# A change to a kernel

A Trainium2 kernel in Tile for eight cores. Each change is traced through the code before it is run; then its result is given, and at the end why.

## The inputs

From the reference program:

~~~python
D_MODEL = 1024
BATCH = 1
SEQ = 512
DEPTH = 1
N_HEADS = 8
N_KV = 2
GQ = N_HEADS // N_KV
HD = 64
Q_WIDTH = N_HEADS * HD
KV_WIDTH = N_KV * HD
WINDOW = 128
BLK = 128
N_FGROUPS = 4
FG_DIM = 128
F_WIDTH = N_FGROUPS * FG_DIM
N_BUCKETS = 32
MAX_DIST = 128
D_FF = 2816
EPS = 1e-6
NEG = -1e30
IN_WIDTH = Q_WIDTH + 2 * KV_WIDTH + F_WIDTH + 2 * D_MODEL
kernel_name = "hybrid_window_gqa_fnet_gated_macaron"
_drawn_inputs = setup_float32
def setup_float32(seed: int = 0) -> dict:
    key = jax.random.key(0)
    ks = jax.random.split(key, 20)
    f32 = jnp.float32
    def w(k, shape, fan_in):
        return jax.random.normal(k, shape, f32) * (fan_in ** -0.5)
    def gain(k, shape):
        return 1.0 + 0.02 * jax.random.normal(k, shape, f32)
    return {
        "x": jax.random.normal(ks[0], (BATCH, SEQ, D_MODEL), f32),
        "g_ffn1": gain(ks[1], (DEPTH, D_MODEL)),
        "w_up1": w(ks[2], (DEPTH, D_MODEL, 2 * D_FF), D_MODEL),
        "w_down1": w(ks[3], (DEPTH, D_FF, D_MODEL), D_FF),
        "g_mix": gain(ks[4], (DEPTH, D_MODEL)),
        "w_in": w(ks[5], (DEPTH, D_MODEL, IN_WIDTH), D_MODEL),
        "b_gate": 0.01 * jax.random.normal(ks[6], (DEPTH, 2 * D_MODEL), f32),
        "sink": 0.5 * jax.random.normal(ks[7], (DEPTH, N_HEADS), f32),
        "rel_bias": 0.5 * jax.random.normal(ks[8], (N_BUCKETS, N_HEADS), f32),
        "w_branch_a": w(ks[9], (DEPTH, Q_WIDTH, D_MODEL), Q_WIDTH),
        "w_branch_b": w(ks[10], (DEPTH, F_WIDTH, D_MODEL), F_WIDTH),
        "w_out": w(ks[11], (DEPTH, D_MODEL, D_MODEL), D_MODEL),
        "g_ffn2": gain(ks[12], (DEPTH, D_MODEL)),
        "w_up2": w(ks[13], (DEPTH, D_MODEL, 2 * D_FF), D_MODEL),
        "w_down2": w(ks[14], (DEPTH, D_FF, D_MODEL), D_FF),
        "g_final": gain(ks[15], (D_MODEL,)),
    }
def setup_float32(seed=0):
    import zlib
    import numpy as np
    out = dict(_drawn_inputs(seed))
    spreads = {}
    factors = {'g_ffn1': 6.11,
     'g_mix': 7.208,
     'b_gate': 64.0,
     'sink': 8.0,
     'g_ffn2': 7.717,
     'g_final': 8.168}
    for name, (base, spread) in spreads.items():
        noise = np.random.default_rng([zlib.crc32(name.encode()), seed]).standard_normal(out[name].shape)
        drawn = base * np.exp(spread * noise) if base else spread * noise
        out[name] = __import__('jax').numpy.asarray(drawn.astype(out[name].dtype))
    for name, factor in factors.items():
        out[name] = (out[name] * factor).astype(out[name].dtype)
    return out
def setup_inputs():
    return {k: jnp.asarray(v).astype(jnp.bfloat16) for k, v in setup_float32(0).items()}
~~~

## The kernel

This version passes the check below.

~~~python
import numpy as np
import ml_dtypes
import concourse.bass as bass
import concourse.tile as tile
from concourse import mybir
BF = mybir.dt.bfloat16
F32 = mybir.dt.float32
F16 = mybir.dt.float16
I32 = mybir.dt.int32
MAGIC = float(0x5F204000)
RS_R1, RS_B, RS_C0, RS_C3 = 2.0172807434242364, -1.3375883791519332, 1.765450589203098, -0.6877953664671215
ACT = mybir.ActivationFunctionType
ALU = mybir.AluOpType
AX = mybir.AxisListType
ENG = mybir.EngineType
ALL = ("core_a", "core_b", "hbm")
EPS = 1e-6
HID = 352
UPW = 2 * HID
ACTN = {(-1, 0), (-1, 1), (-1, 2), (-1, 3), (0, 2), (0, 3), (2, 1), (2, 2)}
def input_shard_spec():
    return {
        "w_down1": (None, ALL, None),
        "w_down2": (None, ALL, None),
        "w_branch_a": (None, None, ALL),
        "w_branch_b": (None, None, ALL),
        "w_out": (None, ALL, None),
    }
def _constants():
    p = np.arange(128)
    ident = np.eye(128)
    ones = np.full((128, 128), 1.0 / 1024)
    sel = (p[:, None] % 16 == np.arange(16)[None, :]).astype(np.float64)
    ang = 2 * np.pi * np.outer(p, p) / 128
    one = np.ones((128, 64))
    epsr = np.zeros((128, 128))
    epsr[0] = np.float32(EPS).astype(ml_dtypes.bfloat16).astype(np.float64)
    epsr[1] = EPS - epsr[0]
    cst = np.concatenate([ident, ones, 0.5 * sel, epsr, one, np.cos(ang), np.sin(ang), ident[::-1]], axis=1)
    s = np.arange(512)
    k1 = np.arange(257)
    k2 = np.arange(1, 256)
    a1 = 2 * np.pi * (np.outer(s, k1) % 512) / 512
    a2 = 2 * np.pi * (np.outer(s, k2) % 512) / 512
    dft = np.concatenate([np.cos(a1), np.sin(a2)], axis=1) / 256.0
    dft = dft.reshape(4, 128, 512).transpose(1, 0, 2).reshape(128, 2048)
    rel = np.arange(512) - 255
    n = np.abs(rel)
    half, max_exact = 16, 8
    n_safe = np.maximum(n, 1).astype(np.float32)
    large = max_exact + (np.log(n_safe / max_exact) / np.log(128 / max_exact) * (half - max_exact)).astype(np.int32)
    large = np.minimum(large, half - 1)
    bucket = (rel > 0).astype(np.int32) * half + np.where(n < max_exact, n, large)
    onehot = np.zeros((33, 512))
    for i in range(512):
        if n[i] <= 128:
            onehot[bucket[i], i] = 1.0
        else:
            onehot[32, i] = -1e30
    bf = lambda a: np.ascontiguousarray(a.astype(np.float32)).astype(ml_dtypes.bfloat16)
    return bf(cst), bf(dft), bf(onehot)
def kernel(tc, ins, outs):
    nc = tc.nc
    out = outs[0]
    cst_np, dft_np, oh_np = _constants()
    cst_d = nc.inline_tensor(cst_np, name="cst_tab")
    dft_d = nc.inline_tensor(dft_np, name="dft_tab")
    oh_d = nc.inline_tensor(oh_np, name="oh_tab")
    sync, act, dve, pe, pool = nc.sync, nc.scalar, nc.vector, nc.tensor, nc.gpsimd
    pid = sync.partition_id()
    from contextlib import ExitStack
    with ExitStack() as es:
        sb = es.enter_context(tc.sbuf_pool(name="sb", bufs=1))
        wk = es.enter_context(tc.sbuf_pool(name="wk", bufs=2))
        dr = es.enter_context(tc.tile_pool(name="dr", bufs=1, space=bass.MemoryType.DRAM))
        psA = es.enter_context(tc.psum_pool(name="psA", bufs=4))
        psD = es.enter_context(tc.psum_pool(name="psD", bufs=2))
        psS = es.enter_context(tc.psum_pool(name="psS", bufs=2))
        def mm_tile():
            return psA.tile([128, 512], F32, name="mm")
        def dn_tile():
            return psD.tile([128, 512], F32, name="dn")
        def sm_tile():
            return psS.tile([128, 512], F32, name="sm")
        xloc = sb.tile([64, 1024], BF, name="xloc")
        cst = sb.tile([128, 464], BF, name="cst")
        trg = sb.tile([128, 384], BF, name="trg")
        ident, ones = cst[:, 0:128], cst[:, 128:256]
        sel50, epsr, one = cst[:, 256:272], cst[0:2, 272:400], cst[0:2, 400:464]
        cosd, sind = trg[:, 0:128], trg[:, 128:256]
        g1b = sb.tile([8, 128], BF, name="g1b")
        gb = sb.tile([24, 128], BF, name="gb")
        gbg = sb.tile([2, 128], BF, name="gbg")
        wu = [sb.tile([128, 8 * UPW + 32], BF, name=f"wu{l}") for l in range(2)]
        wd = [sb.tile([128, 3, 1024], BF, name=f"wd{l}") for l in range(2)]
        wqk = sb.tile([128, 8, 128], BF, name="wqk")
        wvf = sb.tile([128, 8, 128], BF, name="wvf")
        wg = sb.tile([128, 2, 8, 128], BF, name="wg")
        wba = sb.tile([64, 8, 128], BF, name="wba")
        wbb = sb.tile([128, 4, 128], BF, name="wbb")
        wo = sb.tile([128, 1024], BF, name="wo")
        dft = sb.tile([128, 4, 512], BF, name="dft")
        oh = sb.tile([33, 512], BF, name="oh")
        rb = sb.tile([33, 1], BF, name="rb")
        skb = sb.tile([1, 1], BF, name="skb")
        scr = dr.tile([1, 512], BF, name="scr")
        bias = sb.tile([128, 384], BF, name="bias")
        brev = sb.tile([128, 384], BF, name="brev")
        w_in = ins["w_in"][0]
        def UPIECE(l, k, i, gated=False):
            v = wu[l][:, 0 : 8 * UPW].rearrange("p (c k f) -> p c k f", c=8, k=2)
            src = ins["w_up1" if l == 0 else "w_up2"][0].rearrange("(c p) (k f) -> p c k f", p=128, k=2)
            sl = slice(4 * i, 4 * i + 4)
            if gated:
                gate(v[0:1, 4 * i, k, 0:1])
            sync.dma_start(out=v[:, sl, k], in_=src[:, sl, k, bass.ds(pid * HID, HID)])
        def load_down(l, w):
            sync.dma_start(out=wd[l][:, 0:2, :], in_=w[0, 0:256].rearrange("(c p) f -> p c f", p=128))
            sync.dma_start(out=wd[l][0:96, 2, :], in_=w[0, 256:352])
        def load_in(dst, start, n):
            sync.dma_start(out=dst, in_=w_in[:, bass.ds(start, n)].rearrange("(c p) f -> p c f", p=128))
        def gate(t):
            dve.memset(t, 0.0)
        act.dma_start(out=cst[:], in_=cst_d[:, 0:464])
        act.dma_start(out=g1b[:], in_=ins["g_ffn1"][0].rearrange("(c p) -> c p", p=128))
        xr = ins["x"][0].rearrange("(j r) d -> j r d", j=4)
        sync.dma_start(out=xloc[:], in_=xr[:, bass.ds(pid * 16, 16), :])
        UPIECE(0, 0, 0)
        UPIECE(0, 0, 1)
        UPIECE(0, 1, 0)
        def SMALL():
            for i, g in enumerate(("g_mix", "g_ffn2", "g_final")):
                src = ins[g][0] if len(ins[g].shape) == 2 else ins[g][:]
                sync.dma_start(out=gb[8 * i : 8 * i + 8, :], in_=src.rearrange("(c p) -> c p", p=128))
            bg = ins["b_gate"][0].rearrange("(k r p) -> k r p", k=2, p=128)
            sync.dma_start(out=gbg[:], in_=bg[:, bass.ds(pid, 1), :].rearrange("k r p -> (k r) p"))
            sync.dma_start(out=rb[0:32, :], in_=ins["rel_bias"][:, bass.ds(pid, 1)])
            sync.dma_start(out=skb[:], in_=ins["sink"][:, bass.ds(pid, 1)])
            sync.dma_start(out=oh[:], in_=oh_d[:, :])
        def LOADS1():
            gate(wd[0][0:1, 0, 0:1])
            load_down(0, ins["w_down1"])
            sync.dma_start(out=trg[:], in_=cst_d[:, 464:848])
            sync.dma_start(out=wbb[:], in_=ins["w_branch_b"][0].rearrange("(c p) f -> p c f", p=128))
            SMALL()
            load_in(wqk[:, :, 0:64], pid * 64, 64)
            load_in(wqk[:, :, 64:128], (pid // 4) * 64 + 512, 64)
            load_in(wvf[:, :, 0:64], (pid // 4) * 64 + 640, 64)
            load_in(wvf[:, :, 64:128], pid * 64 + 768, 64)
            for h in range(2):
                sync.dma_start(out=dft[:, 2 * h : 2 * h + 2].rearrange("p c k -> p (c k)"), in_=dft_d[:, 1024 * h : 1024 * h + 1024])
        def GPIECE(k, h):
            gate(wg[0:1, k, 4 * h, 0:1])
            start = pid * 128 + (1280 + 1024 * k)
            src = w_in[:, bass.ds(start, 128)].rearrange("(c p) f -> p c f", p=128)
            sync.dma_start(out=wg[:, k, 4 * h : 4 * h + 4], in_=src[:, 4 * h : 4 * h + 4])
        def APIECE():
            gate(wba[0:1, 0, 0:1])
            sync.dma_start(out=wba[:], in_=ins["w_branch_a"][0].rearrange("(c p) f -> p c f", p=64))
        def OPIECE():
            gate(wo[0:1, 0:1])
            sync.dma_start(out=wo[:], in_=ins["w_out"][0])
        def WPIECE(h):
            w = ins["w_down2"]
            gate(wd[1][0:1, h, 0:1])
            n = 96 if h == 2 else 128
            sync.dma_start(out=wd[1][0:n, h, :], in_=w[0, h * 128 : h * 128 + n])
        hsrc = [[sb.tile([128, 128], F16, name=f"hs{s}{j}") for j in range(4)] for s in range(3)]
        hall = [[sb.tile([128, 8, 8, 16], F16, name=f"ha{s}{j}") for j in range(4)] for s in range(3)]
        rc = [[sb.tile([128, 1024], BF, name=f"rc{s}{j}") for j in range(4)] for s in range(3)]
        rt = sb.tile([128, 512], BF, name="rt")
        rtall = sb.tile([128, 8, 512], BF, name="rtall")
        ot = [sb.tile([64, 128], BF, name=f"ot{n}") for n in range(4)]
        otall = [sb.tile([64, 8, 128], BF, name=f"oa{n}") for n in range(4)]
        yall = [sb.tile([128, 1024], BF, name=f"yall{j}") for j in range(4)]
        shared = [t[:] for s in range(3) for t in hall[s] + rc[s]] + [rtall[:]] + [t[:] for t in otall] + [t[:] for t in yall]
        cc = es.enter_context(tc.collective(replica_groups=[list(range(8))], shared_outs=shared, sems=37))
        semi = iter(cc.sems)
        def gather(dst, src, pat, dst_ap=None):
            s = next(semi)
            dst_ap = dst[:] if dst_ap is None else dst_ap
            n = cc.remote_dma_broadcast_einops(dst_ap, src, remote_sem=s, repeat=pat)
            cc.wait_inc(s, n, acquire=[dst_ap])
        def gatherh(dst, src):
            gather(dst, src[:], "R p f -> S p R f", dst_ap=dst[:].rearrange("p r c q -> p r (c q)"))
        def scatter(dst, src):
            s = next(semi)
            n = cc.remote_dma_broadcast_einops(dst[:], src[:], remote_sem=s, rearrange="R (S q) f -> S (R q) f")
            cc.wait_inc(s, n, acquire=[dst[:]])
        es.enter_context(tc.manual_schedule(engines={ENG.PE, ENG.Activation, ENG.DVE, ENG.Pool, ENG.SP}))
        gT = sb.tile([128, 34], F32, name="gT")
        xT = sb.tile([128, 8, 64], F32, name="xT")
        dve.memset(wu[0][:, 8 * UPW :], 0.0)
        dve.memset(wu[1][:, 8 * UPW :], 0.0)
        dve.memset(rb[32:33, :], 1.0)
        warm = sb.tile([128, 512], BF, name="warm")
        dve.memset(warm[:], 0.0)
        zr = sb.tile([128, 32], BF, name="zr")
        zx = sb.tile([64, 32], BF, name="zx")
        ssel = sb.tile([128, 4, 32], F32, name="ssel")
        gfin = sb.tile([128, 256], BF, name="gfin")
        yTs = [sb.tile([128, 8, 32], BF, name=f"yT{j}") for j in range(3)]
        for zt in [zr[:], zx[32:64, :], ssel[:], gfin[:]] + [t[:] for t in yTs]:
            dve.memset(zt, 0.0)
        dum = sb.tile([1, 2], F32, name="dum")
        dve.memset(dum[:], 1.0)
        def rsq(m, n, nm):
            r = wk.tile([128, n], F32, name=nm)
            act.activation(r[:], m, ACT.Abs_reciprocal_sqrt, scale=RS_C3 * RS_C3)
            return r
        def RSQLOAD():
            act.activation(dum[:, 1:2], dum[:, 0:1], ACT.Abs_reciprocal_sqrt)
        def SILULOAD():
            act.activation(dum[:, 1:2], dum[:, 0:1], ACT.Silu)
        def EXPLOAD():
            act.activation(dum[:, 1:2], dum[:, 0:1], ACT.Exp)
        def rsqrt(m, n, nm):
            y = wk.tile([128, n], F32, name=nm + "y")
            t = wk.tile([128, n], F32, name=nm + "t")
            q = wk.tile([128, n], F32, name=nm + "q")
            dve.tensor_scalar(y[:].bitcast(I32), m.bitcast(I32), -0.5, MAGIC, op0=ALU.mult, op1=ALU.add)
            dve.tensor_tensor(t[:], y[:], y[:], op=ALU.mult)
            dve.tensor_tensor(t[:], t[:], m, op=ALU.mult)
            dve.scalar_tensor_tensor(q[:], t[:], RS_B, t[:], op0=ALU.add, op1=ALU.mult)
            dve.scalar_tensor_tensor(y[:], t[:], RS_R1, y[:], op0=ALU.subtract, op1=ALU.mult)
            dve.scalar_tensor_tensor(y[:], q[:], RS_C0, y[:], op0=ALU.add, op1=ALU.mult)
            return y
        def warmup(n, w=512):
            junk = sm_tile()
            for _ in range(n):
                pe.matmul(junk[:, 0:w], lhsT=warm[:, 0:128], rhs=warm[:, 0:w], start=True, stop=True)
        RSQLOAD()
        warmup(6)
        t = sm_tile()
        pe.matmul(t[:, 0:8], lhsT=g1b[:], rhs=ident[0:8, 0:8], start=True, stop=True)
        act.activation(gT[:, 0:8], t[:, 0:8], ACT.Copy, scale=RS_C3)
        x0 = sm_tile()
        for c in range(8):
            pe.matmul(x0[:, c * 16 : c * 16 + 16], lhsT=xloc[0:16, c * 128 : c * 128 + 128], rhs=ident[0:16, 0:16], start=True, stop=True)
        x0v = x0[:, 0:128].rearrange("p (c t) -> p c t", c=8)
        sq00 = sb.tile([128, 8, 16], BF, name="sq00")
        act.activation(sq00[:], x0v, ACT.Square)
        xp = mm_tile()
        for c in range(8):
            pe.matmul(xp[:, c * 64 : c * 64 + 64], lhsT=xloc[:, c * 128 : c * 128 + 128], rhs=ident[0:64, 0:64], start=True, stop=True)
        xpv = xp[:].rearrange("p (c t) -> p c t", c=8)
        ss0 = sm_tile()
        pe.matmul(ss0[:, 0:16], lhsT=epsr, rhs=one[:, 0:16], start=True, stop=False)
        for c in range(8):
            pe.matmul(ss0[:, 0:16], lhsT=ones, rhs=sq00[:, c, :], start=False, stop=(c == 7))
        rs0 = rsq(ss0[:, 0:16], 16, "rn")
        sq0 = sb.tile([128, 8, 64], BF, name="sq0")
        act.activation(sq0[:], xpv, ACT.Square)
        g8 = gT[:, 0:8].unsqueeze(2)
        gx00 = sb.tile([128, 8, 16], F32, name="gx00")
        dve.tensor_tensor(gx00[:], x0v, g8.to_broadcast([128, 8, 16]), op=ALU.mult)
        def hmul(dst, gx, rsb, s, j):
            if (s, j) in ACTN:
                dve.scalar_tensor_tensor(dst, gx, -1.0, rsb, op0=ALU.mult, op1=ALU.mult)
            else:
                dve.tensor_tensor(dst, gx, rsb, op=ALU.mult)
        def hput(j, gx, rs):
            hmul(hsrc[0][j][:].rearrange("p (c q) -> p c q", c=8), gx, rs.unsqueeze(1).to_broadcast([128, 8, 16]), -1, j)
            gatherh(hall[0][j], hsrc[0][j])
        hput(0, gx00[:], rs0[:])
        UPIECE(0, 1, 1, gated=True)
        ssp = sm_tile()
        pe.matmul(ssp[:, 0:64], lhsT=epsr, rhs=one, start=True, stop=False)
        for c in range(8):
            pe.matmul(ssp[:, 0:64], lhsT=ones, rhs=sq0[:, c, :], start=False, stop=(c == 7))
        rsr = rsq(ssp[:, 0:64], 64, "r0")
        act.activation(xT[:], xpv, ACT.Copy)
        SILULOAD()
        gx0 = sb.tile([128, 8, 64], F32, name="gx0")
        dve.tensor_tensor(gx0[:], xpv, g8.to_broadcast([128, 8, 64]), op=ALU.mult)
        warmup(4)
        for j in range(1, 4):
            hput(j, gx0[:, :, 16 * j : 16 * j + 16], rsr[:, 16 * j : 16 * j + 16])
        LOADS1()
        xres = [[xT[:, :, 16 * j : 16 * j + 16] for j in range(4)]]
        for s in range(3):
            xres.append([sb.tile([128, 8, 16], F32, name=f"xr{s}{j}")[:] for j in range(4)])
        hid = {}
        gu = {}
        def upmm(l, j, base):
            ha = hall[0 if l == 0 else 2][j]
            t = mm_tile()
            for h in range(3):
                for c in range(8):
                    o = c * UPW + base + h * 128
                    pe.matmul(t[:, h * 128 : h * 128 + 128], lhsT=wu[l][:, o : o + 128], rhs=ha[:, :, c, :], start=(c == 0), stop=(c == 7))
            return t
        def UPA(l, j):
            g = upmm(l, j, 0)
            a = wk.tile([128, 384], F32, name="ag")
            act.activation(a[:], g[:, 0:384], ACT.Silu)
            gu[l, j] = a
        def UPB(l, j):
            a = gu[l, j]
            u = upmm(l, j, HID)
            hd = wk.tile([128, 3, 128], BF, name="hd")
            dve.tensor_tensor(hd[:].rearrange("p h t -> p (h t)"), a[:], u[:, 0:384], op=ALU.mult)
            hid[l, j] = hd
        def evac_rs(s, j, tiles):
            pd = wk.tile([128, 1024], BF, name="pd")
            if s == 1 and j > 0:
                act.activation(pd[:, 0:512], tiles[0][:], ACT.Copy)
            else:
                dve.tensor_copy(pd[:, 0:512], tiles[0][:])
            act.activation(pd[:, 512:1024], tiles[1][:], ACT.Copy)
            scatter(rc[s][j], pd)
        def DOWN(l, j):
            hd = hid[l, j]
            tiles = []
            for half in range(2):
                t = dn_tile()
                for h in range(3):
                    k = 96 if h == 2 else 128
                    pe.matmul(t[:], lhsT=hd[0:k, h, :], rhs=wd[l][0:k, h, half * 512 : half * 512 + 512], start=(h == 0), stop=(h == 2))
                tiles.append(t)
            evac_rs(0 if l == 0 else 2, j, tiles)
        st = {}
        def SUM(s, j):
            t = sm_tile()
            for c in range(8):
                pe.matmul(t[:, c * 16 : c * 16 + 16], lhsT=rc[s][j][:, c * 128 : c * 128 + 128], rhs=sel50, start=True, stop=True)
            x1 = xres[s + 1][j]
            dve.tensor_tensor(x1, t[:, 0:128].rearrange("p (c q) -> p c q", c=8), xres[s][j], op=ALU.add)
            sq = wk.tile([128, 128], BF, name="sq")
            act.activation(sq[:].rearrange("p (c q) -> p c q", c=8), x1, ACT.Square)
            gx = wk.tile([128, 8, 16], F32, name="gx")
            gcol = gT[:, 8 * (s + 1) : 8 * (s + 1) + 8]
            dve.tensor_tensor(gx[:], x1, gcol.unsqueeze(2).to_broadcast([128, 8, 16]), op=ALU.mult)
            st[s, j] = (sq, gx)
        def NORMA(s, j):
            sq, gx = st[s, j]
            t = sm_tile()
            pe.matmul(t[:, 0:16], lhsT=epsr, rhs=one[:, 0:16], start=True, stop=False)
            for c in range(8):
                pe.matmul(t[:, 0:16], lhsT=ones, rhs=sq[:, c * 16 : c * 16 + 16], start=False, stop=(c == 7))
            st["r", s, j] = (rsq if (s, j) in ACTN else rsqrt)(t[:, 0:16], 16, "rn")
        def NORMB(s, j):
            rs, gx = st["r", s, j], st[s, j][1]
            rsb = rs[:].unsqueeze(1).to_broadcast([128, 8, 16])
            if s < 2:
                hmul(hsrc[s + 1][j][:].rearrange("p (c q) -> p c q", c=8), gx[:], rsb, s, j)
                gatherh(hall[s + 1][j], hsrc[s + 1][j])
            else:
                yT = yTs[j]
                hmul(yT[:, :, 0:16], gx[:], rsb, s, j)
                st["y", j] = yT
        def NORM(s, j):
            NORMA(s, j)
            NORMB(s, j)
        def TOKTAB():
            dve.tensor_copy(zr[:, 0:16], sel50)
            dve.tensor_copy(zx[32:64, 0:16], ident[32:64, 48:64])
            gf = ins["g_final"][:]
            for g in range(4):
                dve.tensor_scalar(ssel[:, g, 0:16], sel50, 1.0 / 512, None, op0=ALU.mult)
                sync.dma_start(out=gfin[32 * g : 32 * g + 16, :], in_=bass.AP(gf.tensor, gf.offset + 256 * g, [[0, 16], [1, 256]]))
        def DOWNL():
            hd = hid[1, 3]
            pd = wk.tile([128, 1024], BF, name="pd")
            for a, n, t in ((0, 512, dn_tile()), (512, 256, dn_tile()), (768, 256, mm_tile())):
                for h in range(3):
                    k = 96 if h == 2 else 128
                    pe.matmul(t[:, 0:n], lhsT=hd[0:k, h, :], rhs=wd[1][0:k, h, a : a + n], start=(h == 0), stop=(h == 2))
                if a == 512:
                    act.activation(pd[:, a : a + n], t[:, 0:n], ACT.Copy)
                else:
                    dve.tensor_copy(pd[:, a : a + n], t[:, 0:n])
                if a != 512:
                    sl = slice(0, 512) if a == 0 else slice(512, 1024)
                    scatter(rc[2][3][:, sl], pd[:, sl])
        def TOK(k):
            if k == 0:
                at["tok"] = mm_tile()
            t = at["tok"]
            src, z, r = (xloc, zx, slice(32, 64)) if k == 0 else (rc[k - 1][3], zr, slice(0, 128))
            for g in range(4):
                pe.matmul(t[32 * g : 32 * g + 32, 0:256], lhsT=z[r], rhs=src[r, 256 * g : 256 * g + 256], start=(k == 0), stop=(k == 3))
        def put(j, y):
            sm, n = next(semi), 0
            for g in range(4):
                n += cc.remote_dma_broadcast_einops(yall[j][:, 256 * g : 256 * g + 256], y[32 * g : 32 * g + 16, :], remote_sem=sm, repeat="R q f -> S (R q) f")
            cc.wait_inc(sm, n, acquire=[yall[j][:]])
            sync.dma_start(out=out[0, 128 * j : 128 * j + 128, :], in_=yall[j][:])
        def TOKN():
            t = at["tok"][:, 0:256]
            jk = sb.tile([128, 256], BF, name="tokj")
            ssq = sb.tile([128, 1], F32, name="tokss")
            act.activation(jk[:], t, ACT.Square, accum_out=ssq[:])
            m = sm_tile()
            pe.matmul(m[:, 0:1], lhsT=epsr, rhs=one[:, 0:1], start=True, stop=False)
            pe.matmul(m[:, 0:1], lhsT=ssel[:].rearrange("p g q -> p (g q)"), rhs=ssq[:], start=False, stop=True)
            ri = sb.tile([128, 1], F32, name="tokri")
            act.activation(ri[:], m[:, 0:1], ACT.Abs_reciprocal_sqrt)
            y = sb.tile([128, 256], BF, name="toky")
            dve.scalar_tensor_tensor(y[:], t, ri[:], gfin[:], op0=ALU.mult, op1=ALU.mult)
            put(3, y)
        def FIN(j):
            yT = st["y", j]
            yq = wk.tile([128, 256], BF, name="yq")
            t = dn_tile()
            for i in range(2):
                for g in range(4):
                    pe.matmul(t[32 * g : 32 * g + 32, 128 * i : 128 * i + 128], lhsT=yT[:, 2 * g + i, :], rhs=ident, start=True, stop=True)
            dve.tensor_copy(yq[:], t[:, 0:256])
            put(j, yq)
        qT = sb.tile([64, 512], F16, name="qT")
        kT = sb.tile([64, 512], F16, name="kT")
        vf = sb.tile([128, 4, 128], BF, name="vf")
        at = {}
        ga = sb.tile([128, 2, 512], F32, name="ga")
        def ZQ(j):
            ha = hall[1][j]
            t = mm_tile()
            for c in range(8):
                pe.matmul(t[:, 0:128], lhsT=wqk[:, c, :], rhs=ha[:, :, c, :], start=(c == 0), stop=(c == 7))
            sl = slice(128 * j, 128 * j + 128)
            act.activation(qT[:, sl], t[0:64, 0:128], ACT.Copy, scale=0.125)
            act.activation(kT[:, sl], t[64:128, 0:128], ACT.Copy)
        def ZF(j):
            ha = hall[1][j]
            t = mm_tile()
            for c in range(8):
                pe.matmul(t[:, 0:128], lhsT=wvf[:, c, :], rhs=ha[:, :, c, :], start=(c == 0), stop=(c == 7))
            vt = wk.tile([128, 128], BF, name="vft")
            act.activation(vt[:], t[:, 0:128], ACT.Copy)
            at["vt", j] = vt
        def ZV(j):
            t = mm_tile()
            pe.matmul(t[:, 0:128], lhsT=at["vt", j][:], rhs=ident, start=True, stop=True)
            act.activation(vf[:, j, :], t[:, 0:128], ACT.Copy)
        def ZG(j, ks=(0, 1)):
            ha = hall[1][j]
            for k in ks:
                t = mm_tile()
                for c in range(8):
                    pe.matmul(t[:, k * 128 : k * 128 + 128], lhsT=wg[:, k, c, :], rhs=ha[:, :, c, :], start=(c == 0), stop=(c == 7))
                act.activation(ga[:, k, 128 * j : 128 * j + 128], t[:, k * 128 : k * 128 + 128], ACT.Tanh, bias=gT[:, 32 + k : 33 + k], scale=0.5)
        scs = [sb.tile([128, 385], F32, name=f"sc{n}") for n in range(4)]
        pps = [sb.tile([128, 385], BF, name=f"pp{n}") for n in range(4)]
        dgs = [sb.tile([128, 128], BF, name=f"dg{n}") for n in range(4)]
        pts = [sb.tile([128, 384], BF, name=f"pt{n}") for n in range(4)]
        dens = sb.tile([128, 4], F32, name="dens")
        def rng(n):
            lo, hi = max(n - 1, 0), min(n + 2, 4)
            return lo, hi, (hi - lo) * 128, (lo - (n - 1)) * 128
        def SCA(n):
            lo, hi, w, b0 = rng(n)
            t = mm_tile()
            pe.matmul(t[:, 0:w], lhsT=qT[:, n * 128 : n * 128 + 128], rhs=kT[:, lo * 128 : hi * 128], start=True, stop=True)
            sc = scs[n]
            mx = sb.tile([128, 1], F32, name=f"mx{n}")
            dve.tensor_tensor_reduce(sc[:, 1 : 1 + w], t[:, 0:w], bias[:, b0 : b0 + w], scale=1.0, scalar=sc[:, 0:1], op0=ALU.add, op1=ALU.max, accum_out=mx[:])
            nm = sb.tile([128, 1], F32, name=f"nm{n}")
            dve.tensor_scalar(nm[:], mx[:], -1.0, None, op0=ALU.mult)
            at["nm", n] = nm
        def SCB(n):
            lo, hi, w, b0 = rng(n)
            act.activation(pps[n][:, 0 : 1 + w], scs[n][:, 0 : 1 + w], ACT.Exp, bias=at["nm", n][:], accum_out=dens[:, n : n + 1])
        def SC2(n):
            rd = wk.tile([128, 1], F32, name="rd")
            dve.reciprocal(rd[:], dens[:, n : n + 1])
            dve.tensor_scalar(dgs[n][:], ident, rd[:], None, op0=ALU.mult)
        def PVT(n):
            lo, hi, w, b0 = rng(n)
            t = mm_tile()
            for i in range(hi - lo):
                pe.matmul(t[:, i * 128 : i * 128 + 128], lhsT=pps[n][:, 1 + i * 128 : 129 + i * 128], rhs=dgs[n][:], start=True, stop=True)
            act.activation(pts[n][:, 0:w], t[:, 0:w], ACT.Copy)
        def PVM(n):
            lo, hi, w, b0 = rng(n)
            t = mm_tile()
            for i in range(hi - lo):
                pe.matmul(t[0:64, 0:128], lhsT=vf[:, lo + i, 0:64], rhs=pts[n][:, i * 128 : i * 128 + 128], start=(i == 0), stop=(i == hi - lo - 1))
            dve.tensor_copy(ot[n][:], t[0:64, 0:128])
            gather(otall[n], ot[n][:], "R d t -> S d R t")
        def TABLES():
            t = sm_tile()
            pe.matmul(t[:, 0:2], lhsT=gbg[:], rhs=ident[0:2, 0:2], start=True, stop=True)
            act.activation(gT[:, 32:34], t[:, 0:2], ACT.Copy, scale=0.5)
            t = sm_tile()
            pe.matmul(t[:, 0:24], lhsT=gb[0:24, :], rhs=ident[0:24, 0:24], start=True, stop=True)
            act.activation(gT[:, 8:32], t[:, 0:24], ACT.Copy, scale=RS_C3)
            t = mm_tile()
            pe.matmul(t[0:1, :], lhsT=rb[:], rhs=oh[:], start=True, stop=True)
            bt = sb.tile([1, 512], BF, name="bt")
            act.activation(bt[:], t[0:1, :], ACT.Copy)
            sync.dma_start(out=scr[:], in_=bt[:])
            flat = scr[:].rearrange("a b -> (a b)")
            toep = bass.AP(flat.tensor, flat.offset, [[1, 128], [1, 384]])
            sync.dma_start(out=brev[:], in_=toep)
            one1 = sb.tile([1, 128], BF, name="one1")
            dve.memset(one1[:], 1.0)
            t = sm_tile()
            pe.matmul(t[:, 0:1], lhsT=one1[:], rhs=skb[:], start=True, stop=True)
            for n in range(4):
                dve.tensor_copy(scs[n][:, 0:1], t[:, 0:1])
        def BIAS():
            t = mm_tile()
            pe.matmul(t[:, 0:384], lhsT=trg[:, 256:384], rhs=brev[:], start=True, stop=True)
            act.activation(bias[:], t[:, 0:384], ACT.Copy)
        wcs = sb.tile([128, 2, 8, 128], BF, name="wcs")
        def WFOLD():
            for k, m in ((0, cosd), (1, sind)):
                for h in range(2):
                    t = mm_tile()
                    for r in range(4):
                        pe.matmul(
                            t[64:128, r * 128 : r * 128 + 128],
                            lhsT=m[:, (r % 2) * 64 : (r % 2) * 64 + 64],
                            rhs=wbb[:, 2 * h + r // 2, :],
                            start=True,
                            stop=True,
                        )
                    dst = wcs[64:128, k, 4 * h : 4 * h + 4].rearrange("p g f -> p (g f)")
                    act.activation(dst, t[64:128, :], ACT.Copy)
        rd_ps = {}
        def RD(j):
            if j == 0:
                rd_ps[0], rd_ps[1] = dn_tile(), dn_tile()
            for h in range(2):
                t = rd_ps[h]
                pe.matmul(t[64:128, 0:256], lhsT=vf[:, j, 64:128], rhs=dft[:, j, 256 * h : 256 * h + 256], start=(j == 0), stop=(j == 3))
            if j == 3:
                act.activation(rt[64:128, 0:256], rd_ps[0][64:128, 0:256], ACT.Copy)
                dve.tensor_copy(rt[64:128, 256:512], rd_ps[1][64:128, 0:256])
                gather(rtall, rt[64:128, :], "R d t -> S d R t", dst_ap=rtall[64:128])
        yp = sb.tile([128, 257], F32, name="yp")
        yqn = sb.tile([128, 257], F32, name="yqn")
        dve.memset(yqn[:, 0:1], 0.0)
        dve.memset(yqn[:, 256:257], 0.0)
        def YBR():
            ty = [mm_tile(), mm_tile()]
            tb = [dn_tile(), dn_tile()]
            for h in range(2):
                n = 257 - 2 * h
                for r in range(8):
                    pe.matmul(ty[h][:, 0:n], lhsT=wcs[64:128, h, r, :], rhs=rtall[64:128, r, 257 * h : 257 * h + n], start=(r == 0), stop=(r == 7))
                    for k in range(2):
                        i, q = divmod(2 * r + k, 8)
                        pe.matmul(tb[h][:, 128 * i : 128 * i + 128], lhsT=wba[:, q, :], rhs=otall[2 * h + i][:, q, :], start=(q == 0), stop=(q == 7))
                if h == 0:
                    act.activation(yp[:], ty[0][:, 0:257], ACT.Copy)
                else:
                    act.activation(yqn[:, 1:256], ty[1][:, 0:255], ACT.Copy)
            at["tb"] = tb
        def BR(j):
            sl = slice(128 * j, 128 * j + 128)
            m1 = wk.tile([128, 128], F32, name="m1")
            tbj = at["tb"][j // 2][:, 128 * (j % 2) : 128 * (j % 2) + 128]
            dve.scalar_tensor_tensor(m1[:], ga[:, 0, sl], 1.0, tbj, op0=ALU.add, op1=ALU.mult)
            m2 = wk.tile([128, 128], F32, name="m2")
            yb = wk.tile([128, 128], F32, name="yb")
            mx = sb.tile([128, 128], BF, name=f"mxt{j}")
            if j < 2:
                dve.tensor_tensor(yb[:], yp[:, sl], yqn[:, sl], op=ALU.subtract)
            else:
                a, b = 512 - 128 * j, 384 - 128 * j
                dve.tensor_tensor(yb[:], yp[:, a:b:-1], yqn[:, a:b:-1], op=ALU.add)
            dve.scalar_tensor_tensor(m2[:], ga[:, 1, sl], 1.0, yb[:], op0=ALU.add, op1=ALU.mult)
            dve.tensor_tensor(mx[:], m1[:], m2[:], op=ALU.add)
            at["m", j] = mx
        def WO(j):
            tiles = []
            for half in range(2):
                t = mm_tile()
                pe.matmul(t[:], lhsT=at["m", j][:], rhs=wo[:, half * 512 : half * 512 + 512], start=True, stop=True)
                tiles.append(t)
            evac_rs(1, j, tiles)
        def W(n=1):
            warmup(n)
        UPA(0, 0)
        UPB(0, 0)
        UPA(0, 1)
        UPB(0, 1)
        WFOLD()
        DOWN(0, 0)
        TABLES()
        GPIECE(0, 0)
        UPA(0, 2)
        GPIECE(0, 1)
        UPIECE(1, 0, 0, True)
        UPB(0, 2)
        SUM(0, 0)
        DOWN(0, 1)
        NORM(0, 0)
        GPIECE(1, 0)
        UPA(0, 3)
        GPIECE(1, 1)
        UPIECE(1, 0, 1, True)
        UPB(0, 3)
        RSQLOAD()
        SUM(0, 1)
        DOWN(0, 2)
        NORM(0, 1)
        DOWN(0, 3)
        ZQ(0)
        SUM(0, 2)
        ZF(0)
        NORM(0, 2)
        ZQ(1)
        SUM(0, 3)
        ZF(1)
        NORM(0, 3)
        EXPLOAD()
        APIECE()
        ZV(0)
        BIAS()
        ZG(0, (0, ))
        ZV(1)
        OPIECE()
        ZG(0, (1, ))
        ZF(2)
        ZQ(2)
        ZV(2)
        SCA(0)
        SCB(0)
        RD(0)
        RD(1)
        SCA(1)
        SC2(0)
        UPIECE(1, 1, 0, True)
        ZF(3)
        ZQ(3)
        ZV(3)
        RD(2)
        RD(3)
        SCA(2)
        SCA(3)
        SCB(1)
        PVT(0)
        SCB(2)
        SCB(3)
        SC2(1)
        W()
        PVM(0)
        PVT(1)
        SC2(2)
        SC2(3)
        ZG(1, (0, ))
        PVM(1)
        PVT(2)
        PVT(3)
        ZG(1, (1, ))
        PVM(2)
        PVM(3)
        UPIECE(1, 1, 1, True)
        W()
        YBR()
        BR(0)
        BR(1)
        ZG(2)
        WO(0)
        WPIECE(0)
        BR(2)
        ZG(3)
        WO(1)
        BR(3)
        WO(2)
        WPIECE(1)
        SUM(1, 0)
        SILULOAD()
        W()
        NORM(1, 0)
        WO(3)
        WPIECE(2)
        W()
        SUM(1, 1)
        W(3)
        NORM(1, 1)
        W(2)
        SUM(1, 2)
        W(2)
        UPA(1, 0)
        NORM(1, 2)
        SUM(1, 3)
        UPB(1, 0)
        NORM(1, 3)
        UPA(1, 1)
        UPB(1, 1)
        TOKTAB()
        DOWN(1, 0)
        UPA(1, 2)
        UPB(1, 2)
        SUM(2, 0)
        DOWN(1, 1)
        NORM(2, 0)
        UPA(1, 3)
        RSQLOAD()
        FIN(0)
        SUM(2, 1)
        UPB(1, 3)
        NORMA(2, 1)
        DOWN(1, 2)
        NORMB(2, 1)
        DOWNL()
        FIN(1)
        TOK(0)
        SUM(2, 2)
        TOK(1)
        NORMA(2, 2)
        TOK(2)
        NORMB(2, 2)
        TOK(3)
        FIN(2)
        TOKN()
~~~

## The check

Each version is built for the chip and then run in the instruction-level simulator with its race detector on. The run must end, and the outputs must be finite and agree with the reference within bounds. A version can fail by a data race, a semaphore race, a deadlock, NaN or inf, wrong values, a read of memory that it has not written, or a refusal by the build. The simulator fills memory that was never written with NaN and refuses most reads of bytes that still belong to an earlier tile. Tile gives a tile its slot at its first write; tiles of one tag take their slots in the order in which the code first writes them, while other ready work may be reordered; a deadlock over slots is found when the kernel is built. The race detector takes semaphore waits and drains, with what follows from them, as order. Queue order serves between TensorE's matmuls and transposes, except in the row-tile case below; on another engine it does not order a compute instruction's write after an earlier compute instruction's read, whatever the distance. It also counts as data races, when nothing orders them, two engines on one PSUM bank and 32-partition quadrant, reads included; two matmuls from different row tiles of one tiling mode into one bank and quadrant; and two Pool instructions in which different Q7 cores both read or both write the same 16 partitions, the cores being counted from each operand's start partition. A wait on an engine's compute instruction covers its earlier compute instructions. Most reads of SBUF or PSUM bytes last written under another tensor's name are refused, padding included.

## Change 1, to the kernel above

~~~diff
--- before.py
+++ after.py
@@ -17,7 +17,7 @@
 EPS = 1e-6
 HID = 352
 UPW = 2 * HID
-ACTN = {(-1, 0), (-1, 1), (-1, 2), (-1, 3), (0, 2), (0, 3), (2, 1), (2, 2)}
+ACTN = {(-1, 0), (-1, 1), (-1, 2), (-1, 3), (0, 2), (0, 3), (1, 0), (1, 1), (1, 2), (1, 3), (2, 1), (2, 2)}
 def input_shard_spec():
     return {
         "w_down1": (None, ALL, None),
@@ -174,7 +174,7 @@
         otall = [sb.tile([64, 8, 128], BF, name=f"oa{n}") for n in range(4)]
         yall = [sb.tile([128, 1024], BF, name=f"yall{j}") for j in range(4)]
         shared = [t[:] for s in range(3) for t in hall[s] + rc[s]] + [rtall[:]] + [t[:] for t in otall] + [t[:] for t in yall]
-        cc = es.enter_context(tc.collective(replica_groups=[list(range(8))], shared_outs=shared, sems=37))
+        cc = es.enter_context(tc.collective(replica_groups=[list(range(8))], shared_outs=shared, sems=40))
         semi = iter(cc.sems)
         def gather(dst, src, pat, dst_ap=None):
             s = next(semi)
@@ -303,7 +303,7 @@
             hid[l, j] = hd
         def evac_rs(s, j, tiles):
             pd = wk.tile([128, 1024], BF, name="pd")
-            if s == 1 and j > 0:
+            if s == 1 and j % 2:
                 act.activation(pd[:, 0:512], tiles[0][:], ACT.Copy)
             else:
                 dve.tensor_copy(pd[:, 0:512], tiles[0][:])
@@ -359,20 +359,20 @@
             for g in range(4):
                 dve.tensor_scalar(ssel[:, g, 0:16], sel50, 1.0 / 512, None, op0=ALU.mult)
                 sync.dma_start(out=gfin[32 * g : 32 * g + 16, :], in_=bass.AP(gf.tensor, gf.offset + 256 * g, [[0, 16], [1, 256]]))
-        def DOWNL():
-            hd = hid[1, 3]
+        def DOWNL(l=1):
+            hd = hid[l, 3]
             pd = wk.tile([128, 1024], BF, name="pd")
             for a, n, t in ((0, 512, dn_tile()), (512, 256, dn_tile()), (768, 256, mm_tile())):
                 for h in range(3):
                     k = 96 if h == 2 else 128
-                    pe.matmul(t[:, 0:n], lhsT=hd[0:k, h, :], rhs=wd[1][0:k, h, a : a + n], start=(h == 0), stop=(h == 2))
+                    pe.matmul(t[:, 0:n], lhsT=hd[0:k, h, :], rhs=wd[l][0:k, h, a : a + n], start=(h == 0), stop=(h == 2))
                 if a == 512:
                     act.activation(pd[:, a : a + n], t[:, 0:n], ACT.Copy)
                 else:
                     dve.tensor_copy(pd[:, a : a + n], t[:, 0:n])
                 if a != 512:
                     sl = slice(0, 512) if a == 0 else slice(512, 1024)
-                    scatter(rc[2][3][:, sl], pd[:, sl])
+                    scatter(rc[2 * l][3][:, sl], pd[:, sl])
         def TOK(k):
             if k == 0:
                 at["tok"] = mm_tile()
@@ -413,33 +413,44 @@
         vf = sb.tile([128, 4, 128], BF, name="vf")
         at = {}
         ga = sb.tile([128, 2, 512], F32, name="ga")
-        def ZQ(j):
+        def ev(e, dst, src, scale=1.0):
+            if e == "a":
+                act.activation(dst, src, ACT.Copy, scale=scale)
+            elif scale == 1.0:
+                dve.tensor_copy(dst, src)
+            else:
+                dve.tensor_scalar(dst, src, scale, None, op0=ALU.mult)
+        def zmm(j, w):
             ha = hall[1][j]
             t = mm_tile()
             for c in range(8):
-                pe.matmul(t[:, 0:128], lhsT=wqk[:, c, :], rhs=ha[:, :, c, :], start=(c == 0), stop=(c == 7))
+                pe.matmul(t[:, 0:128], lhsT=w[:, c, :], rhs=ha[:, :, c, :], start=(c == 0), stop=(c == 7))
+            return t
+        def ZQ(j, e="d"):
+            t = zmm(j, wqk)
             sl = slice(128 * j, 128 * j + 128)
-            act.activation(qT[:, sl], t[0:64, 0:128], ACT.Copy, scale=0.125)
-            act.activation(kT[:, sl], t[64:128, 0:128], ACT.Copy)
-        def ZF(j):
-            ha = hall[1][j]
-            t = mm_tile()
-            for c in range(8):
-                pe.matmul(t[:, 0:128], lhsT=wvf[:, c, :], rhs=ha[:, :, c, :], start=(c == 0), stop=(c == 7))
+            ev(e, qT[:, sl], t[0:64, 0:128], 0.125)
+            ev(e, kT[:, sl], t[64:128, 0:128])
+        def ZF(j, e="a"):
+            t = zmm(j, wvf)
             vt = wk.tile([128, 128], BF, name="vft")
-            act.activation(vt[:], t[:, 0:128], ACT.Copy)
+            ev(e, vt[:], t[:, 0:128])
             at["vt", j] = vt
-        def ZV(j):
+        def ZV(j, e="a"):
             t = mm_tile()
             pe.matmul(t[:, 0:128], lhsT=at["vt", j][:], rhs=ident, start=True, stop=True)
-            act.activation(vf[:, j, :], t[:, 0:128], ACT.Copy)
-        def ZG(j, ks=(0, 1)):
-            ha = hall[1][j]
-            for k in ks:
-                t = mm_tile()
-                for c in range(8):
-                    pe.matmul(t[:, k * 128 : k * 128 + 128], lhsT=wg[:, k, c, :], rhs=ha[:, :, c, :], start=(c == 0), stop=(c == 7))
-                act.activation(ga[:, k, 128 * j : 128 * j + 128], t[:, k * 128 : k * 128 + 128], ACT.Tanh, bias=gT[:, 32 + k : 33 + k], scale=0.5)
+            ev(e, vf[:, j, :], t[:, 0:128])
+        def ZG(j, k, raw=False):
+            t = zmm(j, wg[:, k])
+            dst = ga[:, k, 128 * j : 128 * j + 128]
+            if raw:
+                dve.tensor_copy(dst, t[:, 0:128])
+            else:
+                act.activation(dst, t[:, 0:128], ACT.Tanh, bias=gT[:, 32 + k : 33 + k], scale=0.5)
+        def ZT(j):
+            for k in range(2):
+                dst = ga[:, k, 128 * j : 128 * j + 128]
+                act.activation(dst, dst, ACT.Tanh, bias=gT[:, 32 + k : 33 + k], scale=0.5)
         scs = [sb.tile([128, 385], F32, name=f"sc{n}") for n in range(4)]
         pps = [sb.tile([128, 385], BF, name=f"pp{n}") for n in range(4)]
         dgs = [sb.tile([128, 128], BF, name=f"dg{n}") for n in range(4)]
@@ -533,36 +544,34 @@
         yqn = sb.tile([128, 257], F32, name="yqn")
         dve.memset(yqn[:, 0:1], 0.0)
         dve.memset(yqn[:, 256:257], 0.0)
-        def YBR():
-            ty = [mm_tile(), mm_tile()]
-            tb = [dn_tile(), dn_tile()]
+        def YB():
             for h in range(2):
                 n = 257 - 2 * h
+                ty = mm_tile()
                 for r in range(8):
-                    pe.matmul(ty[h][:, 0:n], lhsT=wcs[64:128, h, r, :], rhs=rtall[64:128, r, 257 * h : 257 * h + n], start=(r == 0), stop=(r == 7))
-                    for k in range(2):
-                        i, q = divmod(2 * r + k, 8)
-                        pe.matmul(tb[h][:, 128 * i : 128 * i + 128], lhsT=wba[:, q, :], rhs=otall[2 * h + i][:, q, :], start=(q == 0), stop=(q == 7))
+                    pe.matmul(ty[:, 0:n], lhsT=wcs[64:128, h, r, :], rhs=rtall[64:128, r, 257 * h : 257 * h + n], start=(r == 0), stop=(r == 7))
                 if h == 0:
-                    act.activation(yp[:], ty[0][:, 0:257], ACT.Copy)
+                    act.activation(yp[:], ty[:, 0:257], ACT.Copy)
                 else:
-                    act.activation(yqn[:, 1:256], ty[1][:, 0:255], ACT.Copy)
-            at["tb"] = tb
-        def BR(j):
+                    dve.tensor_copy(yqn[:, 1:256], ty[:, 0:255])
+        m2 = sb.tile([128, 512], F32, name="m2")
+        def YM(h):
+            yb = wk.tile([128, 256], F32, name="yb")
+            if h == 0:
+                dve.tensor_tensor(yb[:], yp[:, 0:256], yqn[:, 0:256], op=ALU.subtract)
+            else:
+                dve.tensor_tensor(yb[:], yp[:, 256:0:-1], yqn[:, 256:0:-1], op=ALU.add)
+            sl = slice(256 * h, 256 * h + 256)
+            dve.scalar_tensor_tensor(m2[:, sl], ga[:, 1, sl], 1.0, yb[:], op0=ALU.add, op1=ALU.mult)
+        def BA(j):
+            t = dn_tile()
+            for q in range(8):
+                pe.matmul(t[:, 0:128], lhsT=wba[:, q, :], rhs=otall[j][:, q, :], start=(q == 0), stop=(q == 7))
             sl = slice(128 * j, 128 * j + 128)
             m1 = wk.tile([128, 128], F32, name="m1")
-            tbj = at["tb"][j // 2][:, 128 * (j % 2) : 128 * (j % 2) + 128]
-            dve.scalar_tensor_tensor(m1[:], ga[:, 0, sl], 1.0, tbj, op0=ALU.add, op1=ALU.mult)
-            m2 = wk.tile([128, 128], F32, name="m2")
-            yb = wk.tile([128, 128], F32, name="yb")
+            dve.scalar_tensor_tensor(m1[:], ga[:, 0, sl], 1.0, t[:, 0:128], op0=ALU.add, op1=ALU.mult)
             mx = sb.tile([128, 128], BF, name=f"mxt{j}")
-            if j < 2:
-                dve.tensor_tensor(yb[:], yp[:, sl], yqn[:, sl], op=ALU.subtract)
-            else:
-                a, b = 512 - 128 * j, 384 - 128 * j
-                dve.tensor_tensor(yb[:], yp[:, a:b:-1], yqn[:, a:b:-1], op=ALU.add)
-            dve.scalar_tensor_tensor(m2[:], ga[:, 1, sl], 1.0, yb[:], op0=ALU.add, op1=ALU.mult)
-            dve.tensor_tensor(mx[:], m1[:], m2[:], op=ALU.add)
+            dve.tensor_tensor(mx[:], m1[:], m2[:, sl], op=ALU.add)
             at["m", j] = mx
         def WO(j):
             tiles = []
@@ -577,11 +586,11 @@
         UPB(0, 0)
         UPA(0, 1)
         UPB(0, 1)
+        DOWN(0, 0)
+        UPA(0, 2)
         WFOLD()
-        DOWN(0, 0)
         TABLES()
         GPIECE(0, 0)
-        UPA(0, 2)
         GPIECE(0, 1)
         UPIECE(1, 0, 0, True)
         UPB(0, 2)
@@ -597,89 +606,90 @@
         SUM(0, 1)
         DOWN(0, 2)
         NORM(0, 1)
-        DOWN(0, 3)
+        DOWNL(0)
         ZQ(0)
         SUM(0, 2)
         ZF(0)
-        NORM(0, 2)
+        NORMA(0, 2)
+        ZG(0, 0, True)
+        NORMB(0, 2)
         ZQ(1)
         SUM(0, 3)
         ZF(1)
-        NORM(0, 3)
+        NORMA(0, 3)
         EXPLOAD()
+        ZG(0, 1, True)
+        NORMB(0, 3)
         APIECE()
+        OPIECE()
+        UPIECE(1, 1, 0, True)
+        BIAS()
         ZV(0)
-        BIAS()
-        ZG(0, (0, ))
         ZV(1)
-        OPIECE()
-        ZG(0, (1, ))
-        ZF(2)
+        ZG(1, 0, True)
         ZQ(2)
-        ZV(2)
         SCA(0)
         SCB(0)
+        ZF(2)
+        SCA(1)
+        SCB(1)
         RD(0)
         RD(1)
-        SCA(1)
+        ZQ(3)
+        ZV(2)
         SC2(0)
-        UPIECE(1, 1, 0, True)
+        SCA(2)
+        SCB(2)
         ZF(3)
-        ZQ(3)
+        RD(2)
+        SCA(3)
+        SCB(3)
+        PVT(0)
         ZV(3)
-        RD(2)
+        SC2(1)
+        PVM(0)
         RD(3)
-        SCA(2)
-        SCA(3)
-        SCB(1)
-        PVT(0)
-        SCB(2)
-        SCB(3)
-        SC2(1)
-        W()
-        PVM(0)
         PVT(1)
         SC2(2)
-        SC2(3)
-        ZG(1, (0, ))
+        ZT(0)
+        ZG(1, 1)
         PVM(1)
         PVT(2)
+        SC2(3)
+        ZG(2, 0)
+        PVM(2)
         PVT(3)
-        ZG(1, (1, ))
-        PVM(2)
+        ZG(2, 1)
         PVM(3)
         UPIECE(1, 1, 1, True)
-        W()
-        YBR()
-        BR(0)
-        BR(1)
-        ZG(2)
+        YB()
+        YM(0)
+        BA(0)
+        BA(1)
         WO(0)
         WPIECE(0)
-        BR(2)
-        ZG(3)
+        ZG(3, 0)
+        ZG(3, 1)
+        RSQLOAD()
+        BA(2)
         WO(1)
-        BR(3)
+        YM(1)
+        BA(3)
+        SUM(1, 0)
         WO(2)
         WPIECE(1)
-        SUM(1, 0)
-        SILULOAD()
-        W()
         NORM(1, 0)
         WO(3)
         WPIECE(2)
-        W()
         SUM(1, 1)
-        W(3)
         NORM(1, 1)
-        W(2)
         SUM(1, 2)
-        W(2)
+        NORM(1, 2)
         UPA(1, 0)
-        NORM(1, 2)
         SUM(1, 3)
+        NORM(1, 3)
+        SILULOAD()
         UPB(1, 0)
-        NORM(1, 3)
         UPA(1, 1)
         UPB(1, 1)
         TOKTAB()
~~~

### Trace

1. Hunks in order.
- `ACTN` gains (1,0)…(1,3): touches the `rn` tag, `hsrc[2]` and the sign in `hmul`.
- `sems=37` becomes 40.
- `evac_rs`: for s=1, DVE takes the first half at j=2 as well as j=0; buffer `pd`, mm banks.
- `DOWNL(l=1)`: parameterised over `hid`, `wd` and `rc[2 * l][3]`.
- `ev`, `zmm`, `ZQ`, `ZF`, `ZV`, `ZG`, `ZT`: evacuation engine is chosen; `ga` may be written raw and tanh'd later in place.
- `YBR`/`BR` become `YB`, `YM`, `BA`: `m2` is now an sb tile of [128,512] F32, `yb` is [128,256], and dn tiles come one per j.
- Schedule: `WFOLD` comes after `UPA(0, 2)`, `DOWNL(0)` replaces `DOWN(0, 3)`, the mix section is reordered, and the W() fillers there are removed.

2. ACTN. Does the sign stay right for s=1? `gT[:, 8:32]` is scaled by `RS_C3`, about -0.688. `rsq` gives 1/(|C3|·sqrt m), so gx·rsq is negative, and `hmul` with -1.0 makes it positive. `NORMA` and `NORMB` both test the same (s, j), so s=1 is consistent. It closes on `(rsq if (s, j) in ACTN else rsqrt)` and `if (s, j) in ACTN`.

3. Semaphore count. hput takes 4, NORMB for s=0 and s=1 takes 8, scatters take 12 plus one extra per DOWNL (two now) = 14, `otall` takes 4, `rtall` 1 and put 4. That is 35, below 40. `next(semi)` cannot run out, and each transfer keeps its own semaphore.

4. DOWNL(0). At a=0 the PSUM goes to `pd[:, 0:512]` and the first scatter is sent. At a=512 ACT fills 512:768, at a=768 DVE fills 768:1024, and the second scatter is sent. The target is `rc[0][3]`, as `2 * l` is 0. `wd[0]` and `hid[0, 3]` are selected by l. Both halves are acquired by their own `wait_inc` before `SUM(0, 3)` reads all 1024 columns. Two dn tiles plus one mm tile fit the two and four slots, each evacuated within the loop. Closed.

5. New engine operands. `ev("d", kT[:, sl], t[64:128, 0:128])` is DVE, one PSUM input at partition 64, output F16 in SBUF at partition 0. `qT` uses `tensor_scalar` with 0.125. Each has one tensor input from PSUM, which the Trainium skill's PSUM page allows to VectorE; the outputs are in SBUF, so the 4-byte PSUM write rule does not bite. In `BA`, `scalar_tensor_tensor` takes `ga` from SBUF and `t` from PSUM, one PSUM tensor only. Closed.

6. Moved reads in attention. `SCA(0)` needs kT blocks 0 and 1: ZQ(0) and ZQ(1) precede it. `SCA(1)` needs block 2: ZQ(2) precedes. `SCA(2)` and `SCA(3)` need block 3: ZQ(3) precedes. `BIAS()` precedes SCA(0), and `scs[n][:, 0:1]` is filled in TABLES. SCB(n) precedes SC2(n), which precedes PVT(n), for n = 0…3. PVM(0) needs `vf` blocks 0, 1; PVM(1) block 2 after ZV(2); PVM(2) block 3 after ZV(3). RD(2) follows ZV(2), and RD(3) follows ZV(3). `vft` with two slots is written in the order 0, 1, 2, 3, and ZV(0), ZV(1) precede ZF(2). ZV(2) precedes ZF(3). Closed.

7. PSUM slots. RD(0) takes both dn slots and holds them to RD(3). Between them, ZQ, ZF, ZV, SCA, PVT and PVM use mm only. The next dn user is BA(0), after RD(3)'s copies. Each mm tile is evacuated by the function that fills it, so no four-slot cycle forms. WFOLD between UPA(0, 2) and UPB(0, 2) finds the gate tile already read by the Silu into `ag`. No deadlock appears.

8. YB, YM, BA. The old reversed slices were 256:128:-1 and 128:0:-1; the new 256:0:-1 gives the same 256 columns for tokens 256…511. `yqn` columns 0 and 256 stay zero. m1 and m2 are the same products as before. `m2` grows from 1024 to 2048 bytes and `yb` from 1024 to 2048, a small growth. YM(0) precedes BA(0) and BA(1); YM(1) precedes BA(3). It follows BA(2)'s line? The listed order is `RSQLOAD()`, `BA(2)`, `WO(1)`, `YM(1)`, `BA(3)`.

9. Correction to step 8: BA(2) is therefore listed before YM(1), and `m2[:, sl]` at j=2 is columns 256:384, which only YM(1) writes (`slice(256 * h, 256 * h + 256)` with h=1). The read in `dve.tensor_tensor(mx[:], m1[:], m2[:, sl], op=ALU.add)` is thus traced in code order: DVE is under `manual_schedule`, so BA(2) reaches `m2[:, 256:384]` first. No memset touches `m2`; YM(0) wrote only 0:256. The bytes read were never written. This is a read of unwritten memory, on every schedule.

10. Gates. Does every `ga` block receive its Tanh? Raw writes: `ZG(0, 0, True)`, `ZG(0, 1, True)`, `ZG(1, 0, True)`. Direct Tanh: ZG(1, 1), ZG(2, 0), ZG(2, 1), ZG(3, 0), ZG(3, 1). The only ZT call is `ZT(0)`, covering j=0 for k=0 and 1. Block k=0, j=1 is left as raw z with no bias and no 0.5. `BA(1)` then computes (z+1)·t instead of (tanh+1)·t. With `g_mix` scaled by 7.208, z spreads over about 7 while tanh is bounded by 1, so tokens 128…255 get a grossly wrong branch a. That would be a wrong-value fault at the end of the run.

11. Remaining places. `evac_rs` with `j % 2` still writes both halves of `pd` before scatter. SUM(1, 0) before WO(2) waits only on WO(0)'s scatters, already issued on every core. APIECE, OPIECE and UPIECE(1, 1, 0) only move earlier; their consumers YB, BA, WO and UPB(1, 0) come later. Removed W() calls carry no data, since `junk` is never read. All close.

12. Weighing. Two faults stand. The missing `ZT(1)` gives finite wrong values, seen only in the outputs. The read of `m2[:, 256:384]` by BA(2) before YM(1) is met while the kernel is built or run, before any output exists, and is certain because the tile's only earlier write covers other columns. Since Tile gave `m2` its slot at YM(0), the tile exists, and the fault is a read of bytes not yet written. The forecast is a refusal of that read, ahead of the wrong gate.

Verdict before the run: it reads memory that it has not written, or goes out of bounds (chance of passing: 2 in 100).

### Result

The version read memory that it had not written, or went out of bounds.

~~~text
concourse.bass_interp.WorkerFailure: Worker process crashed during simulation: 3 (exit code 1), 5 (exit code 1), 6 (exit code 1)
Worker 3 raised RuntimeError: Attempt to read data for sbuf tensor m2_358 (id: 130) accessed memory that's uninitialized
(The other workers' errors are in this exception's `raised`, and on stderr.)
~~~

## Trying a fix

Step 9: the read of `m2_358` that worker 3 reports as uninitialized is `BA(2)` on columns 256:384, ahead of `YM(1)`. `YM(1)` must precede `BA(2)`. Step 10 also holds: `ga` block k=0, j=1 needs its Tanh, so j=1 goes raw for both k, then `ZT(1)`.

~~~diff
--- before.py
+++ after.py
@@ -653,5 +653,6 @@
         SC2(2)
         ZT(0)
-        ZG(1, 1)
+        ZG(1, 1, True)
+        ZT(1)
         PVM(1)
         PVT(2)
@@ -672,7 +673,7 @@
         ZG(3, 1)
         RSQLOAD()
+        YM(1)
         BA(2)
         WO(1)
-        YM(1)
         BA(3)
         SUM(1, 0)
~~~

`YM(1)` follows `ZG(3, 1)` and `YB()`, so its gates and both halves of the spectrum exist before it fills `m2[:, 256:512]`. `ZT(1)` precedes `YM(0)` and `BA(1)` and applies Tanh once to each j=1 block. No tile, semaphore or transfer is added. The remaining risk is a fault in the reordered attention or in the second `DOWNL` that the crash hid; steps 4, 6 and 7 speak against it. Chance of passing: 88 in 100.

The patched version passed the check.

The run confirms that the uninitialized read of `m2` is gone, and its values agree with the reference; the patched version was not run on a chip. The patch cures the order. `YM(1)` now stands before `BA(2)` and `WO(1)`; all three calls already stood after `ZG(3, 1)` in the version that failed. Block j=1 takes one more DVE copy and one more Tanh pass. Calling `ZG(1, 0)` without raw was another place for the gate. Neither hunk was tested alone.

## Why change 1 failed

The deciding rule is the check's refusal to read bytes never written; it comes from the check's description, and the order comes from the code. Before the change, `BR(j)` computed its own `m2` just before the add. A chip would be harmed too (not run): the add would take stale SBUF bytes into block 2, and `WO(2)` would scatter products of them to every core.

The trace in hindsight. Step 9 decided it, and step 3's total of 35 and step 8's byte counts recount correctly.

Step 3, "each transfer keeps its own semaphore": in `put`, four broadcasts share one `sm`, and a single `cc.wait_inc` takes their summed count. The total of 35 slots is not changed by this.

Step 7, "Each mm tile is evacuated by the function that fills it": the tile of `TOK(0)` to `TOK(3)` is read in `TOKN`.

Step 11, "only move earlier": `APIECE()` is an unmoved line, and `ZG(0, 1, True)` now precedes it. Its consumer list is also short: `UPA(1, 0)` reads columns 256 to 383 of 704, so 32 columns of the k = 1 half, before `UPB(1, 0)`. It also names `YB`, which reads `wcs` and `rtall` and none of the three pieces; `wba` is now read by `BA` alone.

Step 10's missing Tanh for `ga[:, 0, 128:256]` follows from the code, but the first run ended before any outputs were compared. The patched version supplies that Tanh together with the new order, so no run shows the wrong gate by itself.

To carry over. When per-block temporaries become one tile written in larger pieces, list for each reader call the columns it needs and find the writer call that precedes it in the schedule; here one reader call sat ahead of the second half's writer.
